# A change to a kernel

A Trainium2 kernel in raw Bass for eight cores. Each change is traced through the code before it is run; then its result is given, and at the end why.

## The inputs

From the reference program:

~~~python
D_MODEL = 1024
BATCH = 1
SEQ = 16384
DEPTH = 1
HEAD_DIM = 64
ATTN_GROUPS = ((128, 1), (512, 4), (2048, 16))
HEADS_PER_GROUP = 4
N_ATTN_HEADS = HEADS_PER_GROUP * len(ATTN_GROUPS)
ATTN_WIDTH = N_ATTN_HEADS * HEAD_DIM
ATTN_OUT_WIDTH = HEADS_PER_GROUP * HEAD_DIM
POOL_WINDOWS = (2, 4, 8, 16)
POOL_GROUP_WIDTH = D_MODEL // 16
POOL_WIDTH = POOL_GROUP_WIDTH * len(POOL_WINDOWS)
N_BRANCHES = 2
IN_WIDTH = 3 * ATTN_WIDTH + POOL_WIDTH + N_BRANCHES * D_MODEL
FFN_HIDDEN = -(-8 * D_MODEL // (3 * 256)) * 256
ROPE_THETA = 10000.0
EPS = 1e-6
NEG_INF = -1e30
kernel_name = "hybrid_dilated_attn_pool_gated_swiglu"
def setup_inputs(seed: int = 0) -> dict:
    key = jax.random.key(seed)
    ks = jax.random.split(key, 13)
    f32 = jnp.float32
    def w(k, shape, fan_in):
        return jax.random.normal(k, shape, f32) * (fan_in ** -0.5)
    def gain(k, n):
        return 1.0 + 0.1 * jax.random.normal(k, (DEPTH, n), f32)
    return {
        "x": jax.random.normal(ks[0], (BATCH, SEQ, D_MODEL), f32),
        "g_pre_mix": gain(ks[1], D_MODEL),
        "w_in": w(ks[2], (DEPTH, D_MODEL, IN_WIDTH), D_MODEL),
        "w_pool_mix": w(ks[3], (DEPTH, len(POOL_WINDOWS), POOL_GROUP_WIDTH, POOL_GROUP_WIDTH), POOL_GROUP_WIDTH),
        "pool_scale": gain(ks[4], POOL_WIDTH),
        "w_proj_attn": w(ks[5], (DEPTH, ATTN_OUT_WIDTH, D_MODEL), ATTN_OUT_WIDTH),
        "w_proj_pool": w(ks[6], (DEPTH, POOL_WIDTH, D_MODEL), POOL_WIDTH),
        "w_out": w(ks[7], (DEPTH, D_MODEL, D_MODEL), D_MODEL),
        "g_post_mix": gain(ks[8], D_MODEL),
        "g_pre_ffn": gain(ks[9], D_MODEL),
        "w_gate_up": w(ks[10], (DEPTH, D_MODEL, 2 * FFN_HIDDEN), D_MODEL),
        "w_down": w(ks[11], (DEPTH, FFN_HIDDEN, D_MODEL), FFN_HIDDEN),
        "g_post_ffn": gain(ks[12], D_MODEL),
    }
~~~

## The kernel

This version passes the check below. Parts that the changes do not touch are left out, as marked.

~~~python
import numpy as np
import concourse.bass as bass
import concourse.mybir as mybir
from concourse.bass_utils import run_bass_kernel_spmd
F32 = mybir.dt.float32
BF16 = mybir.dt.bfloat16
AF = mybir.ActivationFunctionType
ALU = mybir.AluOpType
NCORES = 8
S = 16384
D = 1024
T = S // NCORES
NT = T // 128
HT = 2048
FF = 2816
NJ = FF // 128
EPS = 1e-6
KB = 1024
DEBUG_TAPS = False
class Ev:
    __slots__ = ("sem", "val")
    def __init__(self, sem, val):
        self.sem = sem
        self.val = val
class Eng:
    def __init__(self, name):
        self.name = name
        self.ops = []
        self.meta = []
        self.sem = None
        self.count = 0
        self.seen = {}
    def wait(self, *evs):
        for ev in evs:
            if ev is None:
                continue
            if isinstance(ev, (list, tuple)):
                self.wait(*ev)
                continue
            key = id(ev.sem)
            if self.seen.get(key, 0) >= ev.val:
                continue
            self.seen[key] = ev.val
            sem, val = ev.sem, ev.val
            self.meta.append(("wait", id(sem), val))
            self.ops.append(lambda e, sem=sem, val=val: e.wait_ge(sem, val))
    def op(self, fn, waits=(), signal=True):
        self.wait(*waits)
        if signal:
            self.count += 1
            sem, val = self.sem, self.count
            self.meta.append(("inc", id(sem), 1))
            self.ops.append(lambda e, fn=fn, sem=sem: fn(e).then_inc(sem, 1))
            return Ev(sem, val)
        self.ops.append(lambda e, fn=fn: fn(e))
        return None
    def last(self):
        return Ev(self.sem, self.count) if self.count else None
    def dma(self, out, in_, dsem, waits=(), **kw):
        self.wait(*waits)
        dsem.count += 16
        sem = dsem.sem
        self.meta.append(("inc", id(sem), 16))
        self.ops.append(lambda e, out=out, in_=in_, sem=sem, kw=kw: e.dma_start(out=out, in_=in_, **kw).then_inc(sem, 16))
        return Ev(sem, dsem.count)
class DSem:
    def __init__(self, sem):
        self.sem = sem
        self.count = 0
class Prog:
# ... lines 71 to 76 left out
        self.sp = Eng("sync")
# ... lines 78 to 81 left out
            e.sem = self.new_sem("p_" + e.name)
        self.nsb = 0
    def new_sem(self, name):
        cm = self.nc.semaphore(name)
        h = cm.__enter__()
        self._ctx.append(cm)
        return h
    def dsem(self, name):
        return DSem(self.new_sem(name))
    def sb(self, name, shape, dtype, off):
        esz = 2 if dtype == BF16 else 4
        n = 1
        for s_ in shape[1:]:
            n *= s_
        assert off % 32 == 0, (name, off)
        assert off + n * esz <= ARENA_BYTES, (name, off, n * esz)
        self.nsb += 1
        return self.nc.alloc_sbuf_tensor_at("%s_%d" % (name, self.nsb), list(shape), dtype, offset=ARENA_BASE + off)
    def barrier(self):
        evs = [e.last() for e in self.cengs]
        for e in self.engs:
            e.wait(*evs)
    def check_deadlock(self):
        semv = {}
        pos = {e.name: 0 for e in self.engs}
        progress = True
        while progress:
            progress = False
            for e in self.engs:
                while pos[e.name] < len(e.meta):
                    kind, sid, val = e.meta[pos[e.name]]
                    if kind == "wait":
                        if semv.get(sid, 0) >= val:
                            pos[e.name] += 1
# ... lines 116 to 130 left out
            def _(e):
                for f in self.pe.ops:
                    f(e)
            @block.scalar
            def _(e):
                for f in self.act.ops:
                    f(e)
            @block.vector
            def _(e):
                for f in self.dve.ops:
                    f(e)
            @block.gpsimd
            def _(e):
                for f in self.pool.ops:
                    f(e)
            @block.sync
            def _(e):
                for f in self.sp.ops:
                    f(e)
        for cm in reversed(self._ctx):
            cm.__exit__(None, None, None)
ARENA_BASE = 18432
ARENA_BYTES = 229376 - ARENA_BASE
class Ring:
    def __init__(self, items):
        self.items = list(items)
        self.free = [None] * len(self.items)
        self.i = 0
    def get(self):
        k = self.i % len(self.items)
        self.i += 1
        return k, self.items[k], self.free[k]
    def release(self, k, ev):
        self.free[k] = ev
def build_program(taps=(), stop_after=None):
    nc = bass.Bass("TRN2", target_bir_lowering=False)
    def din(name, shape, dt=F32):
        return nc.dram_tensor(name, list(shape), dt, kind="ExternalInput").ap()
# ... lines 169 to 174 left out
    wg_d = din("wg", [8, 128, 2, 8, 128])
    wmix_d = din("wmix", [4, 64, 64])
    wpa_d = din("wpa", [128, 2, D])
    wpp_d = din("wpp", [128, 2, D])
# ... lines 179 to 183 left out
    gpost_d = din("gpost", [128, D])
# ... lines 185 to 193 left out
    out_d = nc.dram_tensor("out", [T, D], F32, kind="ExternalOutput").ap()
    x1s_d = nc.dram_tensor("x1s", [T, D], F32, kind="Internal").ap()
    tap_d = {}
    for name, shape, dt in taps:
        tap_d[name] = nc.dram_tensor("tap_" + name, list(shape), dt, kind="ExternalOutput").ap()
    P = Prog(nc)
    pe, act, dve, pool, sp = P.pe, P.act, P.dve, P.pool, P.sp
    d_tap = P.dsem("d_tap")
    def tap(name, ap):
        if name not in tap_d:
            return
        P.barrier()
        nd = len(tap_d[name].shape)
        idx = tuple(slice(None) for _ in range(nd))
        evt = sp.dma(tap_d[name][idx], ap, d_tap)
        for e_ in P.engs:
            e_.wait(evt)
    def finish():
        P.barrier()
        P.run()
        pscm.__exit__(None, None, None)
        return nc
    pscm = nc.psum_tensor("ps", [128, 8, 512], F32)
    ps = pscm.__enter__()
    bank_free = [None] * 8
    o = 0
    def take(nbytes):
        nonlocal o
        r = o
        o += (nbytes + 63) // 64 * 64
        return r
    ident = P.sb("ident", [128, 128], BF16, take(256))
    rotm = P.sb("rotm", [128, 128], BF16, take(256))
    masks = P.sb("masks", [128, 3, 512], BF16, take(3072))
# ... lines 228 to 241 left out
    R_HT = take(32 * KB)
    R_K = take(35328)
    R_Q = take(24 * KB)
    R_V = take(36480)
    R_W = take(24 * KB)
    R_WS = take(8 * KB)
    R_ST = take(17 * KB)
    R_ZT = take(8 * KB)
    R_YP = take(8 * KB)
    R_PT = take(4 * KB)
    R_END = o
# ... lines 253 to 257 left out
    KOFF = [1920, 1536, 0]
    qT = P.sb("qT", [128, 6, 2048], BF16, R_Q)
    R_X = R_V + 8 * KB
    v_part = [(0, 16, P.sb("vA0", [128, 16, 4, 64], BF16, R_V)), (16, 48, P.sb("vA1", [128, 32, 4, 64], BF16, R_X)),
              (48, 69, P.sb("vA2", [128, 21, 4, 64], BF16, R_X + 16512))]
    def v_blk(blk):
        for lo, hi, t in v_part:
            if lo <= blk < hi:
                return t[:, blk - lo, :, :]
# ... lines 267 to 274 left out
    ev_ms4 = dve.op(lambda e: e.memset(wmixb[:, :, :], 0.0))
    pool.wait(ev_ms1)
    dve.wait(ev_const)
    wqk = P.sb("wqk", [128, 12, 8, 128], BF16, R_W)
    wvr = P.sb("wvr", [128, 3, 8, 256], BF16, R_YP)
# ... lines 280 to 284 left out
    def pq_add(group, out, in_, waits=()):
        if group not in pq_sem:
            pq_sem[group] = P.dsem("d_pq_" + group)
            pq_left[group] = 0
        pq_left[group] += 1
        pq.append((group, out, in_, waits))
    def pq_issue(n=1):
        for _ in range(n):
            if not pq:
                return
            group, out, in_, waits = pq.pop(0)
            pq_ev[group] = pool.dma(out, in_, pq_sem[group], waits=list(waits))
            pq_left[group] -= 1
    def pq_need(group):
        while pq_left[group] > 0:
            pq_issue(1)
        return pq_ev[group]
# ... lines 302 to 314 left out
    for g in range(4):
        c, hf = g // 2, g % 2
        pq_add("wmix", wmixb[64 * hf:64 * hf + 64, c, 64 * hf:64 * hf + 64], wmix_d[g, :, :], waits=[ev_ms4])
    pe.wait(pq_need("ident"))
    ss_col = [0]
    rstd_mode = {"act": False}
    def rstd_chain(ev_ss, col):
        if rstd_mode["act"]:
            e1 = act.op(lambda e: e.activation(out=msA[:, col:col + 1], in_=ssA[:, col:col + 1], func=AF.Sqrt, scale=1.0 / D, bias=EPS), waits=[ev_ss])
            return dve.op(lambda e: e.reciprocal(out=rsA[:, col:col + 1], in_=msA[:, col:col + 1]), waits=[e1])
        e1 = pool.op(lambda e: e.tensor_scalar(out=msA[:, col:col + 1], in0=ssA[:, col:col + 1], scalar1=1.0 / D, scalar2=EPS,
                                               op0=ALU.mult, op1=ALU.add), waits=[ev_ss])
        e2 = pool.op(lambda e: e.tensor_tensor(out=rsA[:, col:col + 1], in0=msA[:, col:col + 1], in1=nhalf[:, :], op=ALU.pow), waits=[e1])
        return e2
    NXB = 4
    NXB_MAX = 10
# ... lines 331 to 335 left out
    def sq_accum(in_ap, col, waits, jl=None, st=None):
        jl = junks if jl is None else jl
        st = junk_st if st is None else st
        k = st["i"] % 2
        st["i"] += 1
        ev = act.op(lambda e: e.activation(out=jl[k][:, :], in_=in_ap, func=AF.Square, accum_out=ssA[:, col:col + 1]),
                    waits=list(waits) + [st["ev"][k]])
        st["ev"][k] = ev
        return ev
# ... lines 345 to 350 left out
    def pa_stage2(pd):
        (xin, xb, col, ev_rs, gvec, dst, dst_col, b2, n) = pd
        if n % 2 == 0 or pa_state.get("all_act"):
            ev_xs = act.op(lambda e: e.activation(out=xsb[b2][:, :], in_=xin[:, :], func=AF.Copy, scale=rsA[:, col:col + 1]),
                           waits=[ev_rs, xsb_free[b2]])
        else:
            ev_xs = dve.op(lambda e: e.tensor_scalar(out=xsb[b2][:, :], in0=xin[:, :], scalar1=rsA[:, col:col + 1], scalar2=None, op0=ALU.mult),
                           waits=[ev_rs, xsb_free[b2]])
        xst_free[xb] = ev_xs
        k_, bank, fr = tr_ring.get()
        psb = ps[:, bank, :].bitcast(BF16).rearrange("p (k t) -> p k t", k=8)
        pe.wait(ev_xs, fr, bank_free[bank])
        ev_tr = None
        for k in range(8):
# ... lines 365 to 367 left out
        ev_ev = dve.op(lambda e: e.tensor_tensor(out=dst[:, :, dst_col:dst_col + 128], in0=psb,
                                                 in1=gvec[:, :].unsqueeze(2).to_broadcast([128, 8, 128]), op=ALU.mult), waits=[ev_tr])
        tr_ring.release(k_, ev_ev)
        bank_free[bank] = ev_ev
        return ev_ev
    def pa_issue_load(src_rows, idx):
        xb = idx % pa_nxb[0]
        return sp.dma(xst[xb][:, :], src_rows, d_x[xb], waits=[xst_free[xb]])
    def norm_transpose_tile(ev_ld, gvec, dst, dst_col, idx):
        xb = idx % pa_nxb[0]
        xin = xst[xb]
        col = ss_col[0] % 48
        ss_col[0] += 1
        ev_sq = sq_accum(xin[:, :], col, [ev_ld])
        ev_rs = rstd_chain(ev_sq, col)
        n = pa_state["n"]
        pa_state["n"] += 1
        pa_state["q"].append((xin, xb, col, ev_rs, gvec, dst, dst_col, n % 2, n))
        while len(pa_state["q"]) > pa_state["lag"]:
            pa_stage2(pa_state["q"].pop(0))
    def pa_flush():
        while pa_state["q"]:
            pa_stage2(pa_state["q"].pop(0))
    def phase_a(src, ntiles, gvec, dst, between=None, pq_from=0, nxb=NXB, lag=1):
        pa_nxb[0] = nxb
        pa_state["lag"] = lag
        NXB = nxb
# ... lines 395 to 408 left out
    def proj_fm(wfn, rhsfn, n, extra_waits=()):
        k_, bank, fr = pj_ring.get()
        pe.wait(fr, bank_free[bank], *extra_waits)
        ev = None
        for k in range(8):
            ev = pe.op(lambda e, k=k: e.matmul(ps[:, bank, 0:n], lhsT=wfn(k), rhs=rhsfn(k), start=(k == 0), stop=(k == 7)),
                       signal=(k == 7))
        return k_, bank, ev
    RS = R_V + 8 * KB
# ... lines 418 to 426 left out
    def load_tables(col0, n=512):
        b = cs_i[0] % 2
        cs_i[0] += 1
        sp.dma(cs[b][0][:, 0:n], cos_d[:, col0:col0 + n], d_cs[b], waits=[cs_free[b]])
        ev = sp.dma(cs[b][1][:, 0:n], sin_d[:, col0:col0 + n], d_cs[b])
        return b, ev
    def q_dst(c, b):
        g = c // 2
        if g == 0:
            return qT[:, c, b * 512:(b + 1) * 512]
        if g == 1:
            return (qT[:, c, :].rearrange("p (r L) -> p r L", r=4)[:, :, b * 128:(b + 1) * 128], 4)
        return (qT[:, c, :].rearrange("p (r L) -> p r L", r=16)[:, :, b * 32:(b + 1) * 32], 16)
    def k_dst(g, pr, e0, n):
        if g == 0:
            return kT[0][:, pr, e0 - KOFF[0]:e0 - KOFF[0] + n]
        if g == 1:
            j0 = (e0 - KOFF[1]) // 4
            return (kT[1][:, pr, :].rearrange("p (r L) -> p r L", r=4)[:, :, j0:j0 + n // 4], 4)
        a0 = e0 // 16
        return (kT[2][:, pr, :].rearrange("p (r L) -> p r L", r=16)[:, :, a0:a0 + n // 16], 16)
    rope_state = {"pending": None, "u": 0, "qb_free": [None, None], "t1_free": [None, None], "t2_free": [None, None]}
    def rope_finish(pd):
# ... lines 450 to 459 left out
        bank_free[bankA] = ev_t1
        pj_ring.release(kB, ev_t2)
        bank_free[bankB] = ev_t2
        if isinstance(dst, tuple):
            dst_ap, rr = dst
            i0 = t1_t[ub][:, 0:n].rearrange("p (j r) -> p r j", r=rr)
            i1 = t2_t[ub][:, 0:n].rearrange("p (j r) -> p r j", r=rr)
            ev_o = pool.op(lambda e: e.tensor_tensor(out=dst_ap, in0=i0, in1=i1, op=ALU.add), waits=[ev_t1, ev_t2])
        else:
            ev_o = pool.op(lambda e: e.tensor_tensor(out=dst, in0=t1_t[ub][:, 0:n], in1=t2_t[ub][:, 0:n], op=ALU.add), waits=[ev_t1, ev_t2])
        rope_state["t1_free"][ub] = ev_o
        rope_state["t2_free"][ub] = ev_o
# ... lines 472 to 488 left out
    def rope_flush():
        prev = rope_state["pending"]
        rope_state["pending"] = None
        if prev is not None:
            return rope_finish(prev)
        return None
    hTh = P.sb("hTh", [128, 8, 2048], BF16, R_Q)
    phase_a(xh, HT // 128, gpre, hTh, pq_from=9, nxb=NXB_MAX, lag=2)
    pe.wait(dve.last())
    vflip = [0]
    def v_block(wv_tile, g, tok_ap_fn, blk, extra_waits=(), evac=None):
        k_, bank, fr = pj_ring.get()
        pe.wait(fr, bank_free[bank], *extra_waits)
        ev = None
        for k in range(8):
# ... lines 504 to 507 left out
        if evac == "act" or (evac is None and vflip[0] % 2):
            ev2 = act.op(lambda e: e.activation(out=v_blk(blk), in_=src, func=AF.Copy), waits=[ev])
        else:
            ev2 = dve.op(lambda e: e.tensor_copy(out=v_blk(blk), in_=src), waits=[ev])
        pj_ring.release(k_, ev2)
        bank_free[bank] = ev2
        return ev2
    def blk_idx(g, s_, m):
        if g == 0:
            return 48 if m == 0 else m - 1
        if g == 1:
            return 49 + s_ if m == 0 else 16 + 4 * s_ + (m - 1)
        return 53 + s_ if m == 0 else 32 + s_
# ... lines 521 to 523 left out
    def it_tables(col0, n=512):
        def f():
            blk_state["cs"] = load_tables(col0, n)
        return f
    def it_rope(wfn, rhsfn, n, dst, ew):
        def f():
            csb, ev_cs = blk_state["cs"]
            rope_unit(wfn, rhsfn, n, csb, ev_cs, dst, users, extra_waits=ew())
        return f
    def it_endblk():
        def f():
            rope_flush()
            cs_free[blk_state["cs"][0]] = users[-1]
        return f
    for b in range(4):
        items.append(it_tables(b * 512))
        for pr in range(2):
            items.append(it_rope(lambda k, pr=pr: wqk[:, 10 + pr, k, :], lambda k, b=b: hTh[:, k, b * 512:(b + 1) * 512], 512,
                                 k_dst(2, pr, b * 512, 512), lambda: [pq_need("wk2"), pq_need("rotm")]))
        if b == 3:
            for pr in range(2):
                items.append(it_rope(lambda k, pr=pr: wqk[:, 8 + pr, k, :], lambda k: hTh[:, k, 1536:2048], 512,
                                     k_dst(1, pr, 1536, 512), lambda: [pq_need("wk1")]))
        items.append(it_endblk())
    items.append(it_tables(1920, 128))
    for pr in range(2):
        items.append(it_rope(lambda k, pr=pr: wqk[:, 6 + pr, k, :], lambda k: hTh[:, k, 1920:2048], 128, kT[0][:, pr, 0:128], lambda: [pq_need("wk0")]))
    items.append(it_endblk())
    items.append(lambda: v_block(wvr, 0, lambda k: hTh[:, k, 1920:2048], blk_idx(0, 0, 0), extra_waits=[pq_need("wv")], evac="dve"))
    for rho in range(4):
        items.append(lambda rho=rho: v_block(wvr, 1, lambda k, rho=rho: hTh[:, k, 1536 + rho:2048:4], blk_idx(1, rho, 0), extra_waits=[pq_need("wv")], evac="dve"))
    for r in range(16):
        items.append(lambda r=r: v_block(wvr, 2, lambda k, r=r: hTh[:, k, r:2048:16], blk_idx(2, r, 0), extra_waits=[pq_need("wv")], evac="dve"))
    def it_u(c):
        def f():
            k_, bank, ev = proj_fm(lambda k, c=c: wu_t[c][:, k, :], lambda k: hTh[:, k, 2032:2048], 16, extra_waits=[pq_need("wu")])
            ev2 = dve.op(lambda e, c=c, bank=bank: e.tensor_copy(out=uh[:, c, :], in_=ps[:, bank, 0:16]), waits=[ev])
            pj_ring.release(k_, ev2)
            bank_free[bank] = ev2
        return f
    for c in range(2):
        items.append(it_u(c))
    def between(i):
        for _ in range(3):
            if items:
                items.pop(0)()
# ... lines 570 to 572 left out
    phase_a(xo, NT, gpre, hT, between=between)
    while items:
        items.pop(0)()
    pa_state["all_act"] = False
    rope_state["qb_dve"] = False
    rstd_mode["act"] = False
    P.barrier()
    users = []
    for b in range(4):
        csb, ev_cs = load_tables(HT + b * 512)
        for c in range(12):
            if c < 6:
                dst = q_dst(c, b)
            else:
                dst = k_dst((c - 6) // 2, (c - 6) % 2, HT + b * 512, 512)
            rope_unit(lambda k, c=c: wqk[:, c, k, :], lambda k, b=b: hT[:, k, b * 512:(b + 1) * 512], 512, csb, ev_cs, dst, users,
                      extra_waits=[pq_need("wq")])
        rope_flush()
        cs_free[csb] = users[-1]
    P.barrier()
    L = 2064
    X = P.sb("X", [128, 2, L], F32, R_X)
    Yc = [P.sb("Y0", [128, L], F32, R_W), P.sb("Y1", [128, L], F32, R_ST)]
    Zc = [P.sb("Z0", [128, L], F32, R_W + 8256), P.sb("Z1", [128, L], F32, R_ST + 8256)]
    zT = P.sb("zT", [128, 2, 2048], BF16, R_ZT)
    ypool = zT
    ev_X = []
    for c in range(2):
        evh = dve.op(lambda e, c=c: e.tensor_copy(out=X[:, c, 0:16], in_=uh[:, c, :]))
        for b in range(4):
            k_, bank, ev = proj_fm(lambda k, c=c: wu_t[c][:, k, :], lambda k, b=b: hT[:, k, b * 512:(b + 1) * 512], 512)
            ev2 = act.op(lambda e, c=c, b=b, bank=bank: e.activation(out=X[:, c, 16 + b * 512:16 + (b + 1) * 512], in_=ps[:, bank, 0:512], func=AF.Copy),
                         waits=[ev])
            pj_ring.release(k_, ev2)
            bank_free[bank] = ev2
        ev_X.append([evh, ev2])
    def window_sums(eng, c):
        Y, Z = Yc[c], Zc[c]
        e1 = eng.op(lambda e: e.tensor_tensor(out=Y[:, 1:L], in0=X[:, c, 1:L], in1=X[:, c, 0:L - 1], op=ALU.add), waits=ev_X[c])
        if c == 0:
            return eng.op(lambda e: e.tensor_tensor(out=Z[64:128, 3:L], in0=Y[64:128, 3:L], in1=Y[64:128, 1:L - 2], op=ALU.add), waits=[e1])
        e2 = eng.op(lambda e: e.tensor_tensor(out=Z[:, 3:L], in0=Y[:, 3:L], in1=Y[:, 1:L - 2], op=ALU.add), waits=[e1])
        e3 = eng.op(lambda e: e.tensor_tensor(out=Y[:, 7:L], in0=Z[:, 7:L], in1=Z[:, 3:L - 4], op=ALU.add), waits=[e2])
        return eng.op(lambda e: e.tensor_tensor(out=Z[64:128, 15:L], in0=Y[64:128, 15:L], in1=Y[64:128, 7:L - 8], op=ALU.add), waits=[e3])
    def window_means(c, ev_sum):
        evz = []
        for (p0, p1, Sx) in ((0, 64, Yc[c]), (64, 128, Zc[c])):
            ez = dve.op(lambda e, p0=p0, p1=p1, Sx=Sx: e.scalar_tensor_tensor(out=zT[p0:p1, c, :], in0=Sx[p0:p1, 16:L], scalar=invw[p0:p1, c:c + 1],
                                                                             in1=X[p0:p1, c, 16:L], op0=ALU.mult, op1=ALU.subtract),
                        waits=[ev_sum] + ev_X[c])
            ez1 = dve.op(lambda e, p0=p0, p1=p1, Sx=Sx: e.tensor_tensor(out=Sx[p0:p1, 16:32], in0=Sx[p0:p1, 16:32], in1=invc[p0:p1, c, :], op=ALU.mult),
                         waits=[ez])
            evz.append(dve.op(lambda e, p0=p0, p1=p1, Sx=Sx: e.tensor_tensor(out=zT[p0:p1, c, 0:16], in0=Sx[p0:p1, 16:32], in1=X[p0:p1, c, 16:32], op=ALU.subtract),
                              waits=[ez1]))
        return evz
    ev_z = [window_means(0, window_sums(dve, 0)), None]
    ev_sum1 = window_sums(pool, 1)
    def v_own(g, s_, m, evac="act"):
        if g == 0:
            cols = slice((m - 1) * 128, m * 128)
        elif g == 1:
            cols = slice(512 * (m - 1) + s_, 512 * m, 4)
        else:
            cols = slice(s_, 2048, 16)
        v_block(wvr, g, lambda k: hT[:, k, cols], blk_idx(g, s_, m), evac=evac)
    for n in range(16):
        v_own(0, 0, 1 + n)
    def pool_mix(c, b):
        k_, bank, fr = pj_ring.get()
        ev = pe.op(lambda e: e.matmul(ps[:, bank, 0:512], lhsT=wmixb[:, c, :], rhs=zT[:, c, b * 512:(b + 1) * 512], start=True, stop=True),
                   waits=[fr, bank_free[bank], pq_need("wmix"), ev_z[c]])
        ev2 = act.op(lambda e: e.activation(out=ypool[:, c, b * 512:(b + 1) * 512], in_=ps[:, bank, 0:512], func=AF.Copy,
                                            scale=pscale[:, c:c + 1]), waits=[ev])
        pj_ring.release(k_, ev2)
        bank_free[bank] = ev2
    acc = P.sb("acc", [128, 2, 2, 2048], F32, R_W)
    PT = [P.sb("PT%d" % i, [128, 2, 512], BF16, off) for i, off in enumerate((R_YP, R_YP + 2 * KB, R_END))]
    pt_free = [None, None, None]
    s_ring = Ring([(0, 1), (2, 3)])
    o_ring = Ring([4, 5])
    pj_ring = Ring([6, 7])
    dve.wait(pq_need("masks"))
    def kcol(g, s_, slot, prev):
        m = 0 if prev else 1
        if g == 0:
            kb = 4 * s_ + slot + m
            return slice(kb * 128, (kb + 1) * 128), blk_idx(0, 0, kb)
        if g == 1:
            return slice(s_ * 640 + 128 * (slot + m), s_ * 640 + 128 * (slot + m + 1)), blk_idx(1, s_, slot + m)
        r = 4 * s_ + slot
        return slice(r * 256 + 128 * m, r * 256 + 128 * (m + 1)), blk_idx(2, r, m)
    def att_scores(u):
        g, s_, half, pr = units[u]
        ks, (b0, b1), frS = s_ring.get()
        pe.wait(frS, bank_free[b0], bank_free[b1])
        for sl in range(2):
            slot = 2 * half + sl
            qs = slice((4 * s_ + slot) * 128, (4 * s_ + slot + 1) * 128)
            for prev in range(2):
                kc, _ = kcol(g, s_, slot, prev)
                col = slice((2 * prev + sl) * 128, (2 * prev + sl + 1) * 128)
                for hf in range(2):
                    ev = pe.op(lambda e, hf=hf, bank=(b0, b1)[hf], qs=qs, kc=kc, col=col: e.matmul(
                        ps[:, bank, col], lhsT=kT[g][64 * hf:64 * hf + 64, pr, kc], rhs=qT[64 * hf:64 * hf + 64, 2 * g + pr, qs], start=True, stop=True),
                        signal=(sl == 1 and prev == 1 and hf == 1))
        k3 = u % 3
        ev_e = act.op(lambda e: e.activation(out=PT[k3][:, :, :], in_=ps[:, b0:b0 + 2, :], func=AF.Exp, scale=0.125), waits=[ev, pt_free[k3]])
        s_ring.release(ks, ev_e)
        bank_free[b0] = ev_e
        bank_free[b1] = ev_e
        mv = 2 if g == 2 else (1 if half == 0 and (g == 1 or s_ == 0) else 0)
        att_ev[u] = dve.op(lambda e: e.tensor_tensor(out=PT[k3][:, :, :], in0=PT[k3][:, :, :], in1=masks[:, mv, :].unsqueeze(1).to_broadcast([128, 2, 512]),
                                                     op=ALU.mult), waits=[ev_e])
    def att_apply(u):
        g, s_, half, pr = units[u]
        k3 = u % 3
        ko, bank, frO = o_ring.get()
        pe.wait(frO, bank_free[bank], att_ev[u])
        for sl in range(2):
            for prev in (1, 0):
                _, blk = kcol(g, s_, 2 * half + sl, prev)
                col = slice((2 * prev + sl) * 128, (2 * prev + sl + 1) * 128)
                for hf in range(2):
                    pe.op(lambda e, hf=hf, sl=sl, prev=prev, blk=blk, col=col: e.matmul(
                        ps[64 * hf:64 * hf + 64, bank, sl * 128:(sl + 1) * 128], lhsT=v_blk(blk)[:, 2 * pr + hf, :], rhs=PT[k3][:, hf, col],
                        start=(prev == 1), stop=(prev == 0)), signal=False)
        for prev in (1, 0):
            for hf in range(2):
                ev = pe.op(lambda e, hf=hf, prev=prev: e.matmul(
                    ps[64 * hf:64 * hf + 64, bank, 256:512], lhsT=onesb[:, :], rhs=PT[k3][:, hf, 256 * prev:256 * (prev + 1)],
                    start=(prev == 1), stop=(prev == 0)), signal=(prev == 0 and hf == 1))
        pt_free[k3] = ev
        src = ps[:, bank, :].rearrange("p (n t) -> p n t", n=2)
        if g == 0:
            t0 = s_ * 512 + half * 256
            dst = acc[:, :, pr, t0:t0 + 256]
        elif g == 1:
            dst = acc[:, :, pr, s_ + 1024 * half:1024 * (half + 1):4]
        else:
            src = ps[:, bank, :].rearrange("p (n r a) -> p n r a", n=2, r=2)
            r0 = 4 * s_ + 2 * half
            dst = acc[:, :, pr, :].rearrange("p n (a r) -> p n r a", r=16)[:, :, r0:r0 + 2, :]
        if g == 0:
            ev2 = act.op(lambda e: e.activation(out=dst, in_=src, func=AF.Copy), waits=[ev, ev_z[0]])
            acc0[0] = ev2
        else:
            ev2 = dve.op(lambda e: e.tensor_tensor(out=dst, in0=src, in1=dst, op=ALU.add), waits=[ev, acc0[0]])
        o_ring.release(ko, ev2)
        bank_free[bank] = ev2
    units = [(g, s_, half, pr) for g in range(3) for s_ in range(4) for half in range(2) for pr in range(2)]
    att_ev = {}
    acc0 = [None]
    fill = {}
    for n in range(16):
        fill.setdefault(9 + n // 2, []).append(lambda n=n: v_own(1, n // 4, 1 + n % 4))
        fill.setdefault(17 + n * 3 // 4, []).append(lambda n=n: v_own(2, n, 1))
    for c in range(2):
        for b in range(4):
            fill.setdefault(2 + 4 * c + b if c == 0 else 8 + b // 2, []).insert(0, lambda c=c, b=b: pool_mix(c, b))
    for u in range(len(units) + 2):
        if u < len(units):
            att_scores(u)
        if u == 6:
            ev_z[1] = window_means(1, ev_sum1)
            act.wait(ev_z[1])
        for f in fill.get(u, ()):
            f()
        if u >= 2:
            att_apply(u - 2)
        if u == 32:
            ev_v = pe.last()
    ev_attn = dve.last()
    tap("hT", hT[:, :, :])
    tap("qT", qT[:, :, :])
    tap("acc", acc[:, :, :, :])
    tap("ypool", ypool[:, :, :])
    if stop_after == "attn":
        return finish()
    wpa = P.sb("wpa", [128, 2, D], BF16, R_YP + 4 * KB)
    wpp = P.sb("wpp", [128, 2, D], BF16, R_PT)
    oT2 = P.sb("oT2", [128, 2, 2048], BF16, R_Q + 16 * KB)
    wgs = [P.sb("wgs0", [128, 2, 8, 128], BF16, R_ST + 8 * KB), P.sb("wgs1", [128, 2, 8, 128], BF16, R_V + 16 * KB)]
    d_wm2 = P.dsem("d_wm2")
    pool.dma(wpa[:, :, :], wpa_d[:, :, :], d_wm2, waits=[ev_v])
    ev_wp = pool.dma(wpp[:, :, :], wpp_d[:, :, :], d_wm2)
    d_wg = [P.dsem("d_wg%d" % i) for i in range(2)]
    ev_wg_next = pool.dma(wgs[0][:, :, :, :], wg_d[0], d_wg[0], waits=[ev_z[1]])
    for b in range(4):
        tok = slice(b * 512, (b + 1) * 512)
        ev_ln = act.op(lambda e, tok=tok: e.activation(out=acc[:, 1, :, tok], in_=acc[:, 1, :, tok], func=AF.Ln), waits=[ev_attn])
        ev_ex = act.op(lambda e, tok=tok: e.activation(out=acc[:, 1, :, tok], in_=acc[:, 1, :, tok], func=AF.Exp, scale=-1.0), waits=[ev_ln])
        dve.op(lambda e, tok=tok: e.tensor_tensor(out=oT2[:, :, tok], in0=acc[:, 0, :, tok], in1=acc[:, 1, :, tok], op=ALU.mult), waits=[ev_ex])
    P.barrier()
    if stop_after == "norm":
        return finish()
    mT = P.sb("mT", [128, 8, 2048], BF16, R_K)
    sga = [P.sb("sga%d" % i, [128, 512], F32, R_V + 20 * KB + i * 2 * KB) for i in range(2)]
    sgp = [P.sb("sgp%d" % i, [128, 512], F32, R_V + 24 * KB + i * 2 * KB) for i in range(2)]
    m1 = [P.sb("m1_%d" % i, [128, 512], F32, R_ST + i * 2 * KB) for i in range(2)]
    m2 = [P.sb("m2_%d" % i, [128, 512], F32, R_ST + 4 * KB + i * 2 * KB) for i in range(2)]
    wout = P.sb("wout", [128, 8, D], BF16, R_W)
    gpost = P.sb("gpost", [128, D], F32, R_W + 16 * KB)
    wg_free = [None, None]
    d_wo = P.dsem("d_wo")
    mring = Ring([(0, 1, 2, 3), (4, 5, 6, 7)])
    sg_free = [None, None]
    m_free = [None, None]
    mu = 0
    for c in range(8):
        wb = c % 2
        ev_wg = ev_wg_next
        if c + 1 < 8:
            ev_wg_next = pool.dma(wgs[(c + 1) % 2][:, :, :, :], wg_d[c + 1], d_wg[(c + 1) % 2], waits=[wg_free[(c + 1) % 2]])
        if c == 1:
            for k in range(8):
                ev_wo = pool.dma(wout[:, k, :], wout_d[:, k, :], d_wo)
            ev_gp = sp.dma(gpost[:, :], gpost_d[:, :], P.dsem("d_gpost"))
        for b in range(4):
            ub = mu % 2
            mu += 1
            km, (b1, b2, b3, b4), frm = mring.get()
            tok = slice(b * 512, (b + 1) * 512)
            pe.wait(frm, bank_free[b1], bank_free[b2], bank_free[b3], bank_free[b4], ev_wg, ev_wp)
            for k in range(8):
                e1 = pe.op(lambda e, k=k, wb=wb, b1=b1, tok=tok: e.matmul(ps[:, b1, :], lhsT=wgs[wb][:, 0, k, :], rhs=hT[:, k, tok], start=(k == 0), stop=(k == 7)),
                           signal=(k == 7))
            for k in range(8):
                e2 = pe.op(lambda e, k=k, wb=wb, b2=b2, tok=tok: e.matmul(ps[:, b2, :], lhsT=wgs[wb][:, 1, k, :], rhs=hT[:, k, tok], start=(k == 0), stop=(k == 7)),
                           signal=(k == 7))
            for p_ in range(2):
                e3 = pe.op(lambda e, p_=p_, c=c, b3=b3, tok=tok: e.matmul(ps[:, b3, :], lhsT=wpa[:, p_, c * 128:(c + 1) * 128], rhs=oT2[:, p_, tok],
                                                                          start=(p_ == 0), stop=(p_ == 1)), signal=(p_ == 1))
            for j in range(2):
                e4 = pe.op(lambda e, j=j, c=c, b4=b4, tok=tok: e.matmul(ps[:, b4, :], lhsT=wpp[:, j, c * 128:(c + 1) * 128], rhs=ypool[:, j, tok],
                                                                        start=(j == 0), stop=(j == 1)), signal=(j == 1))
            if b == 3:
                wg_free[wb] = e2
            ea = act.op(lambda e, ub=ub, b1=b1: e.activation(out=sga[ub][:, :], in_=ps[:, b1, :], func=AF.Sigmoid), waits=[e1, sg_free[ub]])
            eb = act.op(lambda e, ub=ub, b2=b2: e.activation(out=sgp[ub][:, :], in_=ps[:, b2, :], func=AF.Sigmoid), waits=[e2])
            em1 = dve.op(lambda e, ub=ub, b3=b3: e.tensor_tensor(out=m1[ub][:, :], in0=ps[:, b3, :], in1=sga[ub][:, :], op=ALU.mult), waits=[ea, e3, m_free[ub]])
            em2 = dve.op(lambda e, ub=ub, b4=b4: e.tensor_tensor(out=m2[ub][:, :], in0=ps[:, b4, :], in1=sgp[ub][:, :], op=ALU.mult), waits=[eb, e4])
            sg_free[ub] = em2
            mring.release(km, em2)
            for bb in (b1, b2, b3, b4):
                bank_free[bb] = em2
            eo = pool.op(lambda e, ub=ub, c=c, tok=tok: e.tensor_tensor(out=mT[:, c, tok], in0=m1[ub][:, :], in1=m2[ub][:, :], op=ALU.add), waits=[em1, em2])
            m_free[ub] = eo
    P.barrier()
    tap("mT", mT[:, :, :])
    if stop_after == "merge":
        return finish()
    wdn = P.sb("wdn", [128, NJ, D], BF16, R_Q + 10 * KB)
    assert R_Q + 54 * KB <= R_W and R_K + 44 * KB <= R_Q + 10 * KB
    gfin = P.sb("gfin", [128, D], F32, R_W + 20 * KB)
    xin = [P.sb("xin%d" % i, [128, D], F32, R_ST + i * 4 * KB) for i in range(4)]
    x1b = [P.sb("x1b0", [128, D], F32, R_PT), P.sb("x1b1", [128, D], F32, R_WS), P.sb("x1b2", [128, D], F32, R_WS + 4 * KB)]
    tb = [P.sb("tb%d" % i, [128, D], F32, R_ZT + i * 4 * KB) for i in range(2)] + [P.sb("tb2", [128, D], F32, R_Q + 54 * KB)]
    assert R_Q + 58 * KB <= R_W
    xs2 = [P.sb("xs2_%d" % i, [128, D], BF16, R_YP + i * 2 * KB) for i in range(2)]
    junks2 = [P.sb("junk2_%d" % i, [128, D], BF16, R_YP + 4 * KB + i * 2 * KB) for i in range(2)]
    junk_st2 = {"i": 0, "ev": [None, None]}
    d_xi = [P.dsem("d_xi%d" % i) for i in range(4)]
    d_x1o = [P.dsem("d_x1o%d" % i) for i in range(3)]
    xin_free = [None, None, None, None]
    x1b_free = [None, None, None]
    tb_free = [None, None, None]
    xs2_free = [None, None]
    pair_ring = Ring([(2, 3), (4, 5), (6, 7)])
    tr_ring2 = Ring([0, 1])
    def pair_ap(pr_):
        return ps[:, pr_[0]:pr_[0] + 2, :].rearrange("p a b -> p (a b)")
    x1_store_ev = {}
    def wout_stage1(i):
        b = i % 4
        ev_x = sp.dma(xin[b][:, :], xo[i * 128:(i + 1) * 128, :], d_xi[b], waits=[xin_free[b]])
        kp, pr_, frp = pair_ring.get()
        pe.wait(frp, bank_free[pr_[0]], bank_free[pr_[1]], ev_wo)
        ev = None
        for hf in range(2):
            for k in range(8):
                ev = pe.op(lambda e, k=k, hf=hf, pr_=pr_: e.matmul(ps[:, pr_[0] + hf, :], lhsT=mT[:, k, i * 128:(i + 1) * 128], rhs=wout[:, k, hf * 512:(hf + 1) * 512],
                                                                  start=(k == 0), stop=(k == 7)), signal=(k == 7 and hf == 1))
        return (i, b, kp, pr_, ev, ev_x)
    def norm_part(pr_, ev_mm, col, gvec, ev_g, b):
        yap = pair_ap(pr_)
        ev_sq = sq_accum(yap, col, [ev_mm], junks2, junk_st2)
        ev_rs = rstd_chain(ev_sq, col)
        ev_t = dve.op(lambda e: e.scalar_tensor_tensor(out=tb[b][:, :], in0=yap, scalar=rsA[:, col:col + 1], in1=gvec[:, :], op0=ALU.mult, op1=ALU.mult),
                      waits=[ev_rs, tb_free[b], ev_g])
        return ev_t
    def add_part(ev_t, xres, ev_xres, outbuf, out_free, b):
        ev_o = pool.op(lambda e: e.tensor_tensor(out=outbuf[:, :], in0=tb[b][:, :], in1=xres[:, :], op=ALU.add), waits=[ev_t, ev_xres, out_free])
        tb_free[b] = ev_o
        return ev_o
    def norm_res(pr_, ev_mm, col, gvec, ev_g, xres, ev_xres, outbuf, out_free, b):
        ev_t = norm_part(pr_, ev_mm, col, gvec, ev_g, b)
        ev_o = add_part(ev_t, xres, ev_xres, outbuf, out_free, b)
        return ev_t, ev_o
    def wout_stage2a(st):
        (i, b, kp, pr_, ev_mm, ev_x) = st
        col = ss_col[0] % 48
        ss_col[0] += 1
        ev_t = norm_part(pr_, ev_mm, col, gpost, ev_gp, i % 3)
        pair_ring.release(kp, ev_t)
        bank_free[pr_[0]] = ev_t
        bank_free[pr_[1]] = ev_t
        return (i, b, ev_t, ev_x)
    def wout_stage2add(st):
        (i, b, ev_t, ev_x) = st
        xb = i % 3
        ev_o = add_part(ev_t, xin[b], ev_x, x1b[xb], x1b_free[xb], i % 3)
        xin_free[b] = ev_o
        ev_st = sp.dma(x1s_d[i * 128:(i + 1) * 128, :], x1b[xb][:, :], d_x1o[xb], waits=[ev_o])
        x1_store_ev[i] = ev_st
        return (i, xb, ev_o, ev_st)
    def wout_stage2b1(st):
        (i, b, ev_o, ev_st) = st
        col2 = ss_col[0] % 48
        ss_col[0] += 1
        ev_sq = sq_accum(x1b[b][:, :], col2, [ev_o], junks2, junk_st2)
        ev_rs = rstd_chain(ev_sq, col2)
        return (i, b, ev_st, col2, ev_rs)
    def wout_stage2b2(st):
        (i, b, ev_st, col2, ev_rs) = st
        b2 = i % 2
        ev_xs = act.op(lambda e: e.activation(out=xs2[b2][:, :], in_=x1b[b][:, :], func=AF.Copy, scale=rsA[:, col2:col2 + 1]), waits=[ev_rs, xs2_free[b2]])
        x1b_free[b] = [ev_xs, ev_st]
        k_, bank, fr = tr_ring2.get()
        psb = ps[:, bank, :].bitcast(BF16).rearrange("p (k t) -> p k t", k=8)
        pe.wait(ev_xs, fr, bank_free[bank])
        ev_tr = None
        for k in range(8):
            ev_tr = pe.op(lambda e, k=k: e.transpose(out=psb[:, k, :], in_=xs2[b2][:, k * 128:(k + 1) * 128], identity=ident[:, :]), signal=(k == 7))
        xs2_free[b2] = ev_tr
        ev_ev = dve.op(lambda e: e.tensor_tensor(out=hT[:, :, i * 128:(i + 1) * 128], in0=psb, in1=gffn[:, :].unsqueeze(2).to_broadcast([128, 8, 128]), op=ALU.mult),
                       waits=[ev_tr])
        tr_ring2.release(k_, ev_ev)
        bank_free[bank] = ev_ev
    wgu_boot = [P.sb("wgub%d" % i, [128, 2, 8, 128], BF16, R_Q + i * 4 * KB) for i in range(2)]
    d_gub = [P.dsem("d_gub%d" % i) for i in range(2)]
    boot_ev = [pool.dma(wgu_boot[i][:, :, :, :], wgu_d[i], d_gub[i]) for i in range(2)]
# ... lines 914 to 949 left out
    def issue_gu(idx):
        hf, j = loads[idx]
        b = idx % 3
        ld_ev[idx] = pool.dma(wgu[b][:, :, :, :], wgu_d[j], d_gu[b], waits=[gu_free[b]])
    ld_ev[0], ld_ev[1] = boot_ev
    def wgu_buf(idx):
        return wgu_boot[idx] if idx < 2 else wgu[idx % 3]
    for hf in range(2):
        for j in range(NJ):
# ... lines 959 to 965 left out
            for b in range(2):
# ... lines 967 to 969 left out
                ka, (ba, bb), fra = ab_ring.get()
                pe.wait(fra, bank_free[ba], bank_free[bb], ld_ev[idx])
                for k in range(8):
                    e1 = pe.op(lambda e, k=k, wbuf=wbuf, ba=ba, tok=tok: e.matmul(ps[:, ba, :], lhsT=wbuf[:, 0, k, :], rhs=hT[:, k, tok], start=(k == 0), stop=(k == 7)),
# ... lines 974 to 977 left out
                if b == 1:
                    gu_free[wb] = e2
                es = act.op(lambda e, ub=ub, ba=ba: e.activation(out=sa[ub][:, :], in_=ps[:, ba, :], func=AF.Silu), waits=[e1, sa_free[ub]])
                ef = dve.op(lambda e, ub=ub, bb=bb, j=j, b=b: e.tensor_tensor(out=ffT[:, j, b * 512:(b + 1) * 512], in0=ps[:, bb, :], in1=sa[ub][:, :], op=ALU.mult),
                            waits=[es, e2])
# ... lines 983 to 987 left out
        for il in range(8):
            i = hf * 8 + il
            b = i % 2
            ev_x1 = sp.dma(xin[b][:, :], x1s_d[i * 128:(i + 1) * 128, :], d_x1i[b], waits=[xin_free[b], x1_store_ev[i]])
            kp, pr_, frp = pair_ring2.get()
            pe.wait(frp, bank_free[pr_[0]], bank_free[pr_[1]], ev_wd, ev_ff)
            ev = None
            for h2 in range(2):
# ... lines 996 to 1005 left out
            xin_free[b] = ev_o
            ev_out = sp.dma(out_d[i * 128:(i + 1) * 128, :], obuf[b][:, :], d_out[b], waits=[ev_o])
            obuf_free[b] = ev_out
            out_evs.append(ev_out)
        dve.wait(pe.last())
    sp.wait(out_evs[-1], out_evs[-2])
    for e_ in P.cengs:
        e_.wait(out_evs[-1], out_evs[-2])
    P.run()
    pscm.__exit__(None, None, None)
    return nc
def _rope_tables():
    half = 32
# ... lines 1019 to 1026 left out
    C = np.ascontiguousarray(cos[:, i].T)
    Sn = np.ascontiguousarray((sin[:, i] * sgn[None, :]).T)
    return C, Sn
_PROG_CACHE = {}
# ... lines 1031 to 1035 left out
    def chunks(wcols, n):
        nc_ = wcols.shape[1] // n
        return np.ascontiguousarray(wcols.reshape(8, 128, nc_, n).transpose(2, 1, 0, 3))
# ... lines 1039 to 1046 left out
    wpa = np.ascontiguousarray(np.asarray(w_proj_attn, f)[0].reshape(2, 128, D).transpose(1, 0, 2))
    wpp = np.ascontiguousarray(np.asarray(w_proj_pool, f)[0].reshape(2, 128, D).transpose(1, 0, 2))
# ... lines 1049 to 1054 left out
    def fm(g):
        return np.ascontiguousarray(np.asarray(g, f).reshape(8, 128).T)
    gpre = fm(g_pre_mix[0])
    gffn = fm(g_pre_ffn[0])
    gpost = np.ascontiguousarray(np.broadcast_to(np.asarray(g_post_mix, f)[0][None, :], (128, D)))
# ... lines 1060 to 1079 left out
        masks = np.stack([np.concatenate([mC, mC, m0, m1], axis=1) for m0, m1 in ((mP, mP), (mH, mP), (mH, mH))], axis=1)
# ... lines 1081 to 1086 left out
        m.update(xh=np.ascontiguousarray(xh_), xo=np.ascontiguousarray(xo), masks=masks, invc=invc,
                 cost=np.ascontiguousarray(C[:, c * T:c * T + HT + T]), sint=np.ascontiguousarray(Sn[:, c * T:c * T + HT + T]))
        in_maps.append(m)
    return in_maps
def kernel(x, g_pre_mix, w_in, w_pool_mix, pool_scale, w_proj_attn, w_proj_pool, w_out,
           g_post_mix, g_pre_ffn, w_gate_up, w_down, g_post_ffn):
    in_maps = _host_inputs(x, g_pre_mix, w_in, w_pool_mix, pool_scale, w_proj_attn, w_proj_pool, w_out,
                           g_post_mix, g_pre_ffn, w_gate_up, w_down, g_post_ffn)
    nc = build_program()
    res = run_bass_kernel_spmd(nc, in_maps, core_ids=list(range(NCORES)))
    out = np.concatenate([np.asarray(r["out"], np.float32) for r in res.results], axis=0)
    return out.reshape(1, S, D)
~~~

## The check

Each version is built for the chip and then run in the instruction-level simulator with its race detector on. The run must end, and the outputs must be finite and agree with the reference within bounds. A version can fail by a data race, a semaphore race, a deadlock, NaN or inf, wrong values, a read of memory that it has not written, or a refusal by the build. The simulator fills memory that was never written with NaN and refuses most reads of bytes that still belong to an earlier tile.

## Change 1, to the kernel above

~~~diff
--- before.py
+++ after.py
@@ -646,8 +646,8 @@
         pj_ring.release(k_, ev2)
         bank_free[bank] = ev2
     acc = P.sb("acc", [128, 2, 2, 2048], F32, R_W)
-    PT = [P.sb("PT%d" % i, [128, 2, 512], BF16, off) for i, off in enumerate((R_YP, R_YP + 2 * KB, R_END))]
-    pt_free = [None, None, None]
+    PT = [P.sb("PT%d" % i, [128, 2, 512], BF16, off) for i, off in enumerate((R_YP, R_YP + 2 * KB, R_END, R_K))]
+    pt_free = [None, None, None, None]
     s_ring = Ring([(0, 1), (2, 3)])
     o_ring = Ring([4, 5])
     pj_ring = Ring([6, 7])
@@ -661,6 +661,8 @@
             return slice(s_ * 640 + 128 * (slot + m), s_ * 640 + 128 * (slot + m + 1)), blk_idx(1, s_, slot + m)
         r = 4 * s_ + slot
         return slice(r * 256 + 128 * m, r * 256 + 128 * (m + 1)), blk_idx(2, r, m)
+    def pt_slot(u):
+        return u % 3 if u < 18 else (u - 18) % 4
     def att_scores(u):
         g, s_, half, pr = units[u]
         ks, (b0, b1), frS = s_ring.get()
@@ -675,17 +677,18 @@
                     ev = pe.op(lambda e, hf=hf, bank=(b0, b1)[hf], qs=qs, kc=kc, col=col: e.matmul(
                         ps[:, bank, col], lhsT=kT[g][64 * hf:64 * hf + 64, pr, kc], rhs=qT[64 * hf:64 * hf + 64, 2 * g + pr, qs], start=True, stop=True),
                         signal=(sl == 1 and prev == 1 and hf == 1))
-        k3 = u % 3
+        k3 = pt_slot(u)
         ev_e = act.op(lambda e: e.activation(out=PT[k3][:, :, :], in_=ps[:, b0:b0 + 2, :], func=AF.Exp, scale=0.125), waits=[ev, pt_free[k3]])
         s_ring.release(ks, ev_e)
         bank_free[b0] = ev_e
         bank_free[b1] = ev_e
         mv = 2 if g == 2 else (1 if half == 0 and (g == 1 or s_ == 0) else 0)
-        att_ev[u] = dve.op(lambda e: e.tensor_tensor(out=PT[k3][:, :, :], in0=PT[k3][:, :, :], in1=masks[:, mv, :].unsqueeze(1).to_broadcast([128, 2, 512]),
+        eng = pool if g and u % 2 == 0 else dve
+        att_ev[u] = eng.op(lambda e: e.tensor_tensor(out=PT[k3][:, :, :], in0=PT[k3][:, :, :], in1=masks[:, mv, :].unsqueeze(1).to_broadcast([128, 2, 512]),
                                                      op=ALU.mult), waits=[ev_e])
     def att_apply(u):
         g, s_, half, pr = units[u]
-        k3 = u % 3
+        k3 = pt_slot(u)
         ko, bank, frO = o_ring.get()
         pe.wait(frO, bank_free[bank], att_ev[u])
         for sl in range(2):
@@ -717,11 +720,28 @@
             acc0[0] = ev2
         else:
             ev2 = dve.op(lambda e: e.tensor_tensor(out=dst, in0=src, in1=dst, op=ALU.add), waits=[ev, acc0[0]])
+            acc_ev[pr] = ev2
         o_ring.release(ko, ev2)
         bank_free[bank] = ev2
-    units = [(g, s_, half, pr) for g in range(3) for s_ in range(4) for half in range(2) for pr in range(2)]
+    units = [(g, s_, half, pr) for g in range(2) for s_ in range(4) for half in range(2) for pr in range(2)]
+    units += [(2, s_, half, pr) for pr in range(2) for s_ in range(4) for half in range(2)]
     att_ev = {}
     acc0 = [None]
+    acc_ev = {}
+    oT2 = P.sb("oT2", [128, 2, 2048], BF16, R_Q + 16 * KB)
+    ev_oT = {}
+    def att_norm(pr, b, eng):
+        tok = slice(b * 512, (b + 1) * 512)
+        ev_ln = act.op(lambda e: e.activation(out=acc[:, 1, pr, tok], in_=acc[:, 1, pr, tok], func=AF.Ln), waits=[acc_ev[pr]])
+        ev_ex = act.op(lambda e: e.activation(out=acc[:, 1, pr, tok], in_=acc[:, 1, pr, tok], func=AF.Exp, scale=-1.0), waits=[ev_ln])
+        ev_oT[(pr, b)] = eng.op(lambda e: e.tensor_tensor(out=oT2[:, pr, tok], in0=acc[:, 0, pr, tok], in1=acc[:, 1, pr, tok], op=ALU.mult),
+                                waits=[ev_ex, acc_ev[pr], qk_done[pr]])
+    wpa = P.sb("wpa", [128, 2, D], BF16, R_YP + 4 * KB)
+    wpp = P.sb("wpp", [128, 2, D], BF16, R_PT)
+    wgs = [P.sb("wgs%d" % i, [128, 2, 8, 128], BF16, R_ST + 8 * KB + i * 4 * KB) for i in range(2)]
+    d_wm2 = P.dsem("d_wm2")
+    d_wg = [P.dsem("d_wg%d" % i) for i in range(2)]
+    qk_done = {}
     fill = {}
     for n in range(16):
         fill.setdefault(9 + n // 2, []).append(lambda n=n: v_own(1, n // 4, 1 + n % 4))
@@ -729,41 +749,34 @@
     for c in range(2):
         for b in range(4):
             fill.setdefault(2 + 4 * c + b if c == 0 else 8 + b // 2, []).insert(0, lambda c=c, b=b: pool_mix(c, b))
-    for u in range(len(units) + 2):
+    LAG = 3
+    for u in range(len(units) + LAG):
         if u < len(units):
             att_scores(u)
+            if u in (39, 47):
+                qk_done[u // 40] = pe.last()
         if u == 6:
             ev_z[1] = window_means(1, ev_sum1)
             act.wait(ev_z[1])
         for f in fill.get(u, ()):
             f()
-        if u >= 2:
-            att_apply(u - 2)
+        if u >= LAG:
+            att_apply(u - LAG)
         if u == 32:
             ev_v = pe.last()
-    ev_attn = dve.last()
+            wg_ev = [pool.dma(wgs[i][:, :, :, :], wg_d[i], d_wg[i], waits=[ev_z[1]]) for i in range(2)]
+            pool.dma(wpa[:, :, :], wpa_d[:, :, :], d_wm2, waits=[ev_v])
+            ev_wp = pool.dma(wpp[:, :, :], wpp_d[:, :, :], d_wm2)
+        if u >= 42 and u % 2 == 0 and u < 49:
+            att_norm(0, (u - 42) // 2, pool)
+    for b in range(4):
+        att_norm(1, b, dve if b % 2 == 0 else pool)
+    ev_yp = act.last()
     tap("hT", hT[:, :, :])
     tap("qT", qT[:, :, :])
     tap("acc", acc[:, :, :, :])
     tap("ypool", ypool[:, :, :])
     if stop_after == "attn":
-        return finish()
-    wpa = P.sb("wpa", [128, 2, D], BF16, R_YP + 4 * KB)
-    wpp = P.sb("wpp", [128, 2, D], BF16, R_PT)
-    oT2 = P.sb("oT2", [128, 2, 2048], BF16, R_Q + 16 * KB)
-    wgs = [P.sb("wgs0", [128, 2, 8, 128], BF16, R_ST + 8 * KB), P.sb("wgs1", [128, 2, 8, 128], BF16, R_V + 16 * KB)]
-    d_wm2 = P.dsem("d_wm2")
-    pool.dma(wpa[:, :, :], wpa_d[:, :, :], d_wm2, waits=[ev_v])
-    ev_wp = pool.dma(wpp[:, :, :], wpp_d[:, :, :], d_wm2)
-    d_wg = [P.dsem("d_wg%d" % i) for i in range(2)]
-    ev_wg_next = pool.dma(wgs[0][:, :, :, :], wg_d[0], d_wg[0], waits=[ev_z[1]])
-    for b in range(4):
-        tok = slice(b * 512, (b + 1) * 512)
-        ev_ln = act.op(lambda e, tok=tok: e.activation(out=acc[:, 1, :, tok], in_=acc[:, 1, :, tok], func=AF.Ln), waits=[ev_attn])
-        ev_ex = act.op(lambda e, tok=tok: e.activation(out=acc[:, 1, :, tok], in_=acc[:, 1, :, tok], func=AF.Exp, scale=-1.0), waits=[ev_ln])
-        dve.op(lambda e, tok=tok: e.tensor_tensor(out=oT2[:, :, tok], in0=acc[:, 0, :, tok], in1=acc[:, 1, :, tok], op=ALU.mult), waits=[ev_ex])
-    P.barrier()
-    if stop_after == "norm":
         return finish()
     mT = P.sb("mT", [128, 8, 2048], BF16, R_K)
     sga = [P.sb("sga%d" % i, [128, 512], F32, R_V + 20 * KB + i * 2 * KB) for i in range(2)]
@@ -780,19 +793,20 @@
     mu = 0
     for c in range(8):
         wb = c % 2
-        ev_wg = ev_wg_next
-        if c + 1 < 8:
-            ev_wg_next = pool.dma(wgs[(c + 1) % 2][:, :, :, :], wg_d[c + 1], d_wg[(c + 1) % 2], waits=[wg_free[(c + 1) % 2]])
+        ev_wg = wg_ev[c]
+        if 1 <= c < 7:
+            wg_ev.append(pool.dma(wgs[(c + 1) % 2][:, :, :, :], wg_d[c + 1], d_wg[(c + 1) % 2], waits=[wg_free[(c + 1) % 2]]))
         if c == 1:
+            pool.wait(*ev_oT.values())
             for k in range(8):
                 ev_wo = pool.dma(wout[:, k, :], wout_d[:, k, :], d_wo)
-            ev_gp = sp.dma(gpost[:, :], gpost_d[:, :], P.dsem("d_gpost"))
+            ev_gp = sp.dma(gpost[:, :], gpost_d[:, :], P.dsem("d_gpost"), waits=list(ev_oT.values()))
         for b in range(4):
             ub = mu % 2
             mu += 1
             km, (b1, b2, b3, b4), frm = mring.get()
             tok = slice(b * 512, (b + 1) * 512)
-            pe.wait(frm, bank_free[b1], bank_free[b2], bank_free[b3], bank_free[b4], ev_wg, ev_wp)
+            pe.wait(frm, bank_free[b1], bank_free[b2], bank_free[b3], bank_free[b4], ev_wg, ev_wp, ev_yp)
             for k in range(8):
                 e1 = pe.op(lambda e, k=k, wb=wb, b1=b1, tok=tok: e.matmul(ps[:, b1, :], lhsT=wgs[wb][:, 0, k, :], rhs=hT[:, k, tok], start=(k == 0), stop=(k == 7)),
                            signal=(k == 7))
@@ -800,6 +814,7 @@
                 e2 = pe.op(lambda e, k=k, wb=wb, b2=b2, tok=tok: e.matmul(ps[:, b2, :], lhsT=wgs[wb][:, 1, k, :], rhs=hT[:, k, tok], start=(k == 0), stop=(k == 7)),
                            signal=(k == 7))
             for p_ in range(2):
+                pe.wait(ev_oT[(p_, b)])
                 e3 = pe.op(lambda e, p_=p_, c=c, b3=b3, tok=tok: e.matmul(ps[:, b3, :], lhsT=wpa[:, p_, c * 128:(c + 1) * 128], rhs=oT2[:, p_, tok],
                                                                           start=(p_ == 0), stop=(p_ == 1)), signal=(p_ == 1))
             for j in range(2):
~~~

### Trace

1. Hunks in order.
- PT gains a fourth buffer at `R_K`, and `pt_free` a fourth entry. Each buffer is [128, 2, 512] BF16, 2048 bytes per partition.
- `pt_slot(u)` is added: `u % 3` below 18, `(u - 18) % 4` from 18 on.
- `att_scores`: the slot comes from `pt_slot`, and the mask multiply runs on Pool for even u with g of 1 or 2.
- `att_apply`: the slot comes from `pt_slot`, and `acc_ev[pr]` is recorded.
- Units: g=2 becomes pr-major. `oT2`, `att_norm`, `wpa`, `wpp`, `wgs`, `d_wm2`, `d_wg` and `qk_done` move ahead of the loop, and wgs[1] moves to R_ST + 12 KB.
- Loop: `LAG = 3` replaces the 2. Weight DMAs issue at u == 32, `att_norm(0, ...)` at u = 42, 44, 46, 48, `att_norm(1, ...)` after the loop, and `ev_yp` is set.
- The old normalisation block and its `P.barrier()` go.
- Merge: `wg_ev` list, waits on `ev_oT` for wout and gpost, and PE waits on `ev_yp` and `ev_oT[(p_, b)]`.

2. Slot sequence. u = 0..17 gives 0,1,2 repeated, so u=15 is 0, u=16 is 1, u=17 is 2. u = 18,19,20,21 gives 0,1,2,3, then 0 at u=22 and 1 at u=46, 2 at u=44+3=47 after correction below. Each slot below u=21 is reused after three units; from 22 on, after four.

3. Correction to step 2's last values: (44-18)%4 = 2, (46-18)%4 = 0 and (47-18)%4 = 1. The reuse distances stand.

4. Does slot reuse still wait for the previous reader? The loop body is `att_scores(u)` first, then fills, then `if u >= LAG: att_apply(u - LAG)`. The event is taken in `waits=[ev, pt_free[k3]]` and set by `pt_free[k3] = ev` in `att_apply`.
- u=0: exp writes PT[0], pt_free[0] is None. No apply.
- u=1, u=2: PT[1], PT[2], both None. No apply.
- u=3: `att_scores(3)` has k3 = 0. `att_apply(0)` has not yet been traced, so pt_free[0] is still None. Then `att_apply(0)` is appended, reading PT[0] on PE.
Under the old lag of 2, apply(0) was traced at u=2 and pt_free[0] was set before scores(3).

5. Does something else order exp(3) after the matmuls of apply(0)? exp(3) waits `ev`, the last score matmul of u=3 on PE. On PE, apply(0) stands after the scores of u=3, so that event covers only what precedes them. The score matmuls of u=3 wait `frS`, the release by exp(1), and the bank_free of banks 2 and 3, also exp(1). Nothing there depends on apply(0). The fill at u=3 is pool_mix(0, 1), whose ACT evacuation is queued after exp(3) and waits only its own matmul. The first `act.wait(ev_z[1])` comes at u=6. So ACT may rewrite PT[0] while PE reads it for unit 0, and no semaphore orders the pair.

6. Does the DVE mask of unit 0 have an order against exp(3)? It reads and writes PT[0] with `waits=[ev_e]` of unit 0. ACT waits on nothing that DVE signals for it before exp(3), since PE's `pe.wait(frO, bank_free[bank], att_ev[u])` is queued behind scores(3). This is a second unordered pair on the same bytes.

7. Middle and last trips. At u=9, slot 0: pt_free[0] holds the apply of unit 3 (traced at u=6), while unit 6 is the live tenant, applied later in trip 9. At u=18, slot 0 is last used by 15, applied in trip 18 after the scores. From u=22, slot 0 was used by 18, applied in trip 21, so the wait is right. At u=47, slot 1 was used by 43, applied at 46: closed. The fault therefore covers every reuse from u=3 to u=20.

8. PT[3] on `R_K`: first written by exp(21), pt_free[3] None. It lies in the kT region. Units 16 and up do not read kT[0], whose size from the printed indices is 2·2176·2 = 8704 bytes. Whether kT[0] starts at R_K is left out, so that placement stays open. If it does, exp(21) waits on scores(21) on PE, behind all g=0 scores, and MATMULs complete in program order by the Trainium skill's TensorE page, which orders the overlay.

9. Pool masks: the operands are PT, PT and masks, all in SBUF, which GpSimd may access. The wait for the masks DMA is only `dve.wait(pq_need("masks"))`. The first Pool use is u=16; exp(16) waits pt_free[1], a PE event behind an `att_ev` of DVE, which follows the DVE wait. The order is transitive: closed by `pe.wait(frO, bank_free[bank], att_ev[u])`.

10. Normalisation early. Units 32..39 are g=2 pr=0. Unit 39 is applied in trip 42, before `att_norm(0, 0, pool)`, so acc_ev[0] is its final add. Its DVE adds are in one queue, and acc_ev[0] is the last, so its value covers them. oT2 row 0 overlays qT chunk 4 (R_Q + 16 KB, 4096 bytes per chunk); `qk_done[0]` is taken after scores(39), the last reader. Row 1 overlays chunk 5, and 47 // 40 = 1 gives the key. Both close. The four trips 42, 44, 46, 48 cover b = 0..3; unit 47 is applied in trip 50, before `att_norm(1, ...)`.

11. Weights. wgs span R_ST + 8192 to R_ST + 16384, inside 17 KB. They overlay Y1 and Z1, and both DMAs wait `ev_z[1]`. wpa and wpp overlay wvr groups 1 and 2; the last v_own(2) is in fill 17 + 45//4 = 28, before `ev_v` at u=32. Semaphore counts: each d_wg gets one DMA at first, so 16, and wg_ev has indices 0 and 1; c = 1..6 append 2..7, each behind `wg_free`. These close.

12. Removed barrier. Merge PE waits `ev_yp`, the last ACT op, which follows every pool_mix evacuation. Overlays of wout and gpost on acc wait all `ev_oT`. mT on R_K is written by Pool after em1 and em2, which wait e3 and e4 on PE, behind all attention matmuls. At c=1 Pool waits for ev_oT events from DVE and from its own earlier ops, so no cycle appears in these lines.

13. Weighing. No deadlock or illegal operand shows in the printed lines. The missing order of steps 4 to 6 is in the emitted program itself, present from u=3 whatever the timing. Wrong attention values may follow, but the detector meets the unordered PT[0] accesses first. The placement of kT stays open and comes later, at u=21. The forecast is a data race between exp(3) on ACT and unit 0's mask and apply on PT[0].

Verdict before the run: it fails with a data race (chance of passing: 3 in 100).

### Result

The version failed with a data race.

~~~text
RaceCondition: Single-core race (core 0)
WRITE(PT0_60_102) without proper synchronization with prior op READ(PT0_60_102) which is PE instruction #1217, but this WRITE is only synchronized with PE instructions through #1205.
Prior Instruction I-1575 :  PE Matmult out=[dt.float32@ps_set+2304:[[4096, 64], [1, 256]]] in=[dt.bfloat16@PT0_60_102_set:[[1024, 128], [1, 256]], dt.bfloat16@onesb_14_56_set:[[64, 128], [1, 64]]] start_tensor_calc=False stop_tensor_calc=True tile_size=(128, 64) tile_position=(0, 0) 
Current Instruction I-6613 : ACT Activation out=[dt.bfloat16@PT0_60_102_set:[[1024, 128], [1, 1024]]] in=[dt.float32@ps_set+1024:[[4096, 128], [1, 1024]], 0, 0.125, 0] func=ActivationFunctionType.Exp  update:S[p_scalar]++1
~~~

## Trying a fix

Step 4 found it. ACT I-6613 is exp(3), writing PT0 from `ps_set+1024`, bank 2; PE I-1575, #1217, is unit 0's `onesb` matmul into bank 4, beyond synchronized #1205. Three-slot reuse needs lag 2; R_K must wait for g=0, so lag 3 should start at trip 21.

~~~diff
--- before.py
+++ after.py
@@ -761,6 +761,7 @@
         for f in fill.get(u, ()):
             f()
-        if u >= LAG:
-            att_apply(u - LAG)
+        lag = 2 if u < 20 else LAG
+        if u >= lag and u != 20:
+            att_apply(u - lag)
         if u == 32:
             ev_v = pe.last()
~~~

Trips 2 to 19 append applies 0 to 17, trip 20 none, and trips 21 to 50 applies 18 to 47, each once. Every slot's last reader is therefore recorded before its next exp, slots 0 to 2 at units 18 to 20 included. Remaining risks are the unprinted placement of kT[0] under PT[3], the Pool masks, and the overlays without the old barrier. Their printed orders close, which outweighs these doubts. Chance of passing: 86 in 100.

The patched version passed the check.

The run confirms that this order closes the race; it was not run on a chip. The patch cures the fault: each `pt_free` entry is set before its slot's next exp. It gives up lag 3 through trip 20. The switch to four slots in `pt_slot` could perhaps come earlier. "R_K must wait for g=0, so lag 3 should start at trip 21" guesses at kT[0]'s left-out placement, and g=0 ends at unit 15; `(u - 18) % 4` fixes 21.

## Why change 1 failed

The rule comes from the code: a slot's last reader must be traced before its next writer fetches `pt_free`, since `waits=[ev, pt_free[k3]]` is read at trace time. The old lag of 2 met it with three slots.

A chip is exposed too: the Trainium skill's architecture page says engines run in parallel and synchronise only through semaphores. The exp may overwrite PT[0] before PE reads it (not run).

The trace in hindsight. Steps 4 and 5 decided it, with the reported buffer and engines. False: step 2, "1 at u=46, 2 at u=44+3=47"; the slots are 0 and 1, as step 3 corrects. Step 1 lists `att_norm` and `qk_done` among the names that move; the diff shows both as new. Step 6's pair with the DVE mask is a real missing order of the same origin, not named by the message; the patched version lacks it, since exp(3) then waits for apply(0), which waits for `att_ev[0]`. Step 8 left the place of kT[0] open. The patched version keeps PT[3] at `R_K`, first written at u=21, after all g=0 scores, and the simulator accepted it; the Pool masks, early normalisation and weight loads passed there too.

To carry over. When the lag of a software pipeline is raised over a buffer ring whose release event is fetched at trace time, check for each reuse that the last reader is traced before the new writer, or that another wait orders the two. At a change of ring size or lag, check the units on both sides of the switch.
